# A change to a kernel

A Trainium2 kernel in raw Bass. Each change is traced through the code before it is run; then its result is given, and at the end why.

## The inputs

From the reference program:

~~~python
D_MODEL = 2048
BATCH = 1
SEQ = 256
DEPTH = 2
D_CONV = 512
D_HGRN = 768
D_RET = 768
D_MIX = D_CONV + D_HGRN + D_RET
CONV_WIDTH = 31
HGRN_HEAD_DIM = 128
HGRN_HEADS = D_HGRN // HGRN_HEAD_DIM
RET_HEAD_DIM = 128
RET_HEADS = D_RET // RET_HEAD_DIM
CHUNK = 64
D_FF = 4 * D_MODEL
ROPE_BASE = 10000.0
LN_EPS = 1e-5
DEEPNORM_ALPHA = (2.0 * DEPTH) ** 0.25
DEEPNORM_BETA = (8.0 * DEPTH) ** -0.25
SPLITS = (D_CONV, D_CONV,
          D_HGRN, D_HGRN, D_HGRN, D_HGRN,
          D_RET, D_RET, D_RET, D_RET)
D_IN = sum(SPLITS)
HEAD_DIM = 128
GRID_W = 64
NA_HEADS = 6
NA_WIN_H = 8
NA_WIN_W = 16
DN_HEADS = 6
DN_CONV = 5
DN_CHUNK = 64
MEM_HEADS = 4
MEM_LEN = 256
DIFF_HEADS = 6
DIFF_VDIM = 2 * HEAD_DIM
Q_BLOCK = 128
ROPE_THETA = 10000.0
EPS = 1e-6
N_EVEN = (DEPTH + 1) // 2
N_ODD = DEPTH // 2
NA_W = NA_HEADS * HEAD_DIM
DN_W = DN_HEADS * HEAD_DIM
MEM_W = MEM_HEADS * HEAD_DIM
DIFF_W = DIFF_HEADS * DIFF_VDIM
MIX_W = NA_W + DN_W + MEM_W
def setup_inputs(seed=0):
    out = dict(first_inputs(seed))
    for name, value in second_inputs(seed + 1).items():
        if name != "x":
            out[name + "_2"] = value
    return out
def setup_inputs(seed=0):
    import zlib
    import numpy as np
    out = dict(_drawn_inputs(seed))
    spreads = {}
    factors = {'b_dw': 5.812,
     'conv_ln_g': 8.0,
     'conv_ln_b': 8.0,
     'hgrn_lb': 8.0,
     'hgrn_norm_g': 8.0,
     'ret_gn_g': 8.0,
     'ret_gn_b': 8.0,
     'mem_norm_g_2': 8.0,
     'na_q_norm_2': 8.0,
     'na_k_norm_2': 8.0,
     'na_rpb_2': 8.0,
     'dn_dt_bias_2': 8.0,
     'dn_out_norm_2': 3.271,
     'e_mem_q_norm_2': 8.0,
     'e_mem_k_norm_2': 8.0,
     'df_q_norm_2': 7.211,
     'df_k_norm_2': 8.0,
     'df_subln_2': 12.714,
     'o_mem_q_norm_2': 8.0,
     'o_mem_k_norm_2': 8.0}
    for name, (base, spread) in spreads.items():
        noise = np.random.default_rng([zlib.crc32(name.encode()), seed]).standard_normal(out[name].shape)
        drawn = base * np.exp(spread * noise) if base else spread * noise
        out[name] = __import__('jax').numpy.asarray(drawn.astype(out[name].dtype))
    for name, factor in factors.items():
        out[name] = (out[name] * factor).astype(out[name].dtype)
    return out
~~~

## The kernel

This version passes the check below. Parts that the changes do not touch are left out, as marked.

~~~python
import math
import numpy as np
import concourse.bass as bass
from concourse import mybir
F32 = mybir.dt.float32
F32R = mybir.dt.float32r
I32 = mybir.dt.int32
ACT = mybir.ActivationFunctionType
ALU = mybir.AluOpType
AX_X = mybir.AxisListType.X
P = 128
SEQ = 256
TT = SEQ // P
D = 2048
KT = D // P
NC = 512
# ... lines 17 to 24 left out
D_IN = 2 * CONV_C + 8 * HW
# ... lines 26 to 28 left out
BLOCKS = 8
KB = KT // BLOCKS
AHEAD = 6
# ... lines 32 to 79 left out
def set_up(nc, dram, out):
# ... lines 81 to 83 left out
    def sb(name, address, shape, dtype=F32):
        size = 4 * int(np.prod(shape[1:]))
        return nc.alloc_sbuf_tensor_at("sb_" + name, shape, dtype, offset=base + address)
# ... lines 87 to 91 left out
    k.sb, k.sb_small = sb, small
    K = 1024
# ... lines 94 to 98 left out
    k.a_hi = sb("a_hi", 80 * K, [P, KT, SEQ], F32R)
    k.a_lo = sb("a_lo", 96 * K, [P, KT, SEQ], F32R)
    k.scratch = 80 * K
    k.p0 = 112 * K
# ... lines 103 to 110 stand in the diff
    k.small, k.small_end = t0 + 2 * K, t0 + 4 * K
    k.stats = small("stats", [P, TT, D // NC, 6])
    k.mv = small("mv", [P, TT, 2])
    k.rstd = small("rstd", [P, TT])
# ... lines 115 to 127 left out
    k.ps_unit = nc.alloc_psum_tensor("ps_unit", [P, 2, TT, NC], F32)
    k.ps = nc.alloc_psum_tensor("ps_mix", [P, 4, NC], F32)
    def count(*names):
        return (Count(nc.alloc_semaphore(name)) for name in names)
# ... lines 132 to 135 left out
    k.count, k.later, k.taken_over = count, later, []
    k.raw_ready = [nc.alloc_semaphore(f"raw_ready{j}") for j in range(BLOCKS)]
    k.hi_ready = nc.alloc_semaphore("hi_ready")
    k.lo_ready = nc.alloc_semaphore("lo_ready")
# ... lines 140 to 147 stand in the diff
    k.stats_units = 0
    k.consts_in, k.row_in, k.eps_set, k.turn_source = count("consts_in", "row_in", "eps_set", "turn_source")
    k.x_in = [Count(nc.alloc_semaphore(f"x_in{c}")) for c in range(D // NC)]
# ... lines 151 to 155 left out
def sp_units(sp, k, weights, units, column=0):
    first = k.block0["sp"]
    k.block0["sp"] += units * BLOCKS
    with sp.Fori(0, units // 2) as i:
        for s in range(2):
            sp_unit(sp, k, weights, 0, i * (2 * BLOCKS) + first, s, i * (2 * NC) + (column + s * NC))
def sp_first_units(sp, k, x, weights):
    w = weights.rearrange("(kt p) n -> p kt n", p=P)
    for c in range(CONV_UNITS * BLOCKS):
        j, at = c % BLOCKS, c // BLOCKS * NC
        if c % 2 == 0 and c // 2 < D // NC:
            cols = slice(c // 2 * NC, (c // 2 + 1) * NC)
# ... lines 168 to 170 left out
    k.block0["sp"] += CONV_UNITS * BLOCKS
def sp_even_out(sp, k, weights):
    first = k.block0["sp"]
    k.block0["sp"] += OUT_UNITS * BLOCKS
    w = weights.rearrange("(kt p) n -> p kt n", p=P)
    for c in range(OUT_UNITS * BLOCKS):
        j, at = c % BLOCKS, c // BLOCKS * NC
        kt = KB * j
# ... lines 179 to 186 left out
def act_split(act, k, b0, c):
    j = c % BLOCKS
    act.wait_ge(k.raw_ready[j], b0 * 2 + 16 * (c // BLOCKS + 1))
    k.nc.scalar.activation(k.w_hi[:, j], k.raw[:, j], ACT.Copy).then_inc(k.hi_ready, 1)
def dve_split(dve, k, b0, c):
    j = c % BLOCKS
    dve.wait_ge(k.hi_ready, b0 + (c + 1))
    k.nc.vector.tensor_tensor(k.w_lo[:, j], k.raw[:, j], k.w_hi[:, j].bitcast(F32), ALU.subtract).then_inc(k.lo_ready, 1)
def pe_block(pe, k, b0, c, hi, lo, tiles=range(TT)):
    s, j = c // BLOCKS % 2, c % BLOCKS
    if 0 in tiles:
        if j == 0:
            pe.wait_ge(k.evacuated, b0 + (c + BLOCKS))
        pe.wait_ge(k.lo_ready, b0 + (c + 1))
    for n in range(KB):
        kt = KB * j + n
        for t in tiles:
            tokens = slice(t * P, (t + 1) * P)
            acc = k.ps_unit[:, s, t, :]
# ... lines 206 to 214 left out
def seam_bank(k, n):
    t, c = SEAM_BANKS[n]
    part = slice(4 * c, 4 * c + 4), slice(t * P, (t + 1) * P)
    return k.ps[:, n % 4, :].rearrange("p (a s) -> p a s", a=4), k.a_hi[:, part[0], part[1]], k.a_lo[:, part[0], part[1]]
def pe_seam_bank(pe, k, tile, n):
    t, c = SEAM_BANKS[n]
    pe.wait_ge(*k.turn_source.next("pe"))
    if n >= 4:
        pe.wait_ge(*k.turn_lo.next("pe bank"))
    for x in range(4):
        last = k.nc.tensor.transpose(k.ps[:, n % 4, x * P:(x + 1) * P], tile(4 * c + x, t), k.ident)
# ... lines 226 to 231 left out
        last = pe_block(pe, k, b0, c0 + j, hi, lo, (0,))
# ... lines 233 to 238 left out
def pe_seam_first(pe, k, b0, tile):
# ... lines 240 to 253 left out
    k.turn_lo.next("pe bank", 4)
def act_seam_bank(act, k, n):
    bank, hi, _ = seam_bank(k, n)
    act.wait_ge(*k.turned.next("act"))
    k.nc.scalar.activation(hi, bank, ACT.Copy).then_inc(*k.turn_hi.up())
# ... lines 259 to 269 left out
def dve_seam_bank(dve, k, n):
    bank, hi, lo = seam_bank(k, n)
    dve.wait_ge(*k.turn_hi.next("dve"))
    k.nc.vector.tensor_tensor(lo, bank, hi.bitcast(F32), ALU.subtract).then_inc(*k.turn_lo.up())
def dve_seam(dve, k, b0, u, chunk, norm):
    c0 = (u + 1) * BLOCKS
    def statistics(t):
        cols = slice(chunk * NC, (chunk + 1) * NC)
# ... lines 278 to 282 left out
        ins = add_residual(k, x, k.ps_unit[:, u % 2, t], norm.scale)
# ... lines 284 to 286 left out
        else:
            ins.then_inc(k.evacuated, BLOCKS)
            dve.wait_ge(k.evacuated, b0 + (u + 3) * BLOCKS)
# ... lines 290 to 312 left out
class LayerNorm:
# ... lines 314 to 317 left out
    def columns(self, dve, k, tile, chunks):
# ... lines 319 to 323 left out
        parts = [(t, slice(c * NC, (c + 1) * NC)) for c in chunks for t in tiles]
        for t, cols in parts:
            last = v.scalar_tensor_tensor(k.x[:, t, cols], k.x[:, t, cols], k.mv[:, t, 0:1], k.gain[:, cols],
                                          ALU.subtract, ALU.mult)
# ... lines 328 to 335 left out
class RootMeanSquare:
# ... lines 337 to 343 left out
    def columns(self, dve, k, tile, chunks):
# ... lines 345 to 352 left out
        for c in chunks:
            cols = slice(c * NC, (c + 1) * NC)
# ... lines 355 to 367 left out
def pe_out_units(pe, k, mixed, tile):
    first = k.block0["pe"]
    k.block0["pe"] += OUT_UNITS * BLOCKS
    pe_turn_start(pe, k, mixed)
    for c in range((OUT_UNITS - 1) * BLOCKS):
# ... lines 373 to 375 left out
    pe_seam_last(pe, k, first, OUT_UNITS - 1, k.a_hi, k.a_lo, tile)
def pe_even_out(pe, k, mixed, tile):
    first = k.block0["pe"]
    k.block0["pe"] += OUT_UNITS * BLOCKS
    pe.wait_ge(*k.dn_qs_kept.next("pe", TT))
    for c in range((OUT_UNITS - 1) * BLOCKS):
        for g in {0: (0, 1, 2), 1: (3,), 2: (4,), 4: (5,), 5: (6, 7)}.get(c, ()):
            if g < EVEN_EARLY:
                if g >= 2:
                    pe.wait_ge(*k.turn_lo.next("pe bank"))
# ... lines 386 to 394 left out
    k.turn_lo.next("pe bank", 5)
    pe_seam_last(pe, k, first, OUT_UNITS - 1, k.a_hi, k.a_lo, tile)
def pe_pair_after_seam(pe, k, tile):
    first = k.block0["pe"]
    k.block0["pe"] += 2 * BLOCKS
# ... lines 400 to 402 left out
def act_out_units(act, k, root):
    first = k.block0["act"]
    k.block0["act"] += OUT_UNITS * BLOCKS
    for c in range(AHEAD, OUT_UNITS * BLOCKS + SEAM - 1):
        act_split(act, k, first, c)
    act_seam(act, k, first, OUT_UNITS * BLOCKS, root)
def dve_out_units(dve, k, norm):
    first = k.block0["dve"]
    k.block0["dve"] += OUT_UNITS * BLOCKS
    k.stats_units += OUT_UNITS
    for u in range(OUT_UNITS - 1):
        for c in range(AHEAD, AHEAD + BLOCKS):
            if c == AHEAD + BLOCKS - 1:
                residual(dve, k, first, u, u, norm.scale)
            dve_split(dve, k, first, u * BLOCKS + c)
    last = OUT_UNITS - 1
    for c in range(AHEAD, BLOCKS + SEAM - 1):
        dve_split(dve, k, first, last * BLOCKS + c)
    dve_seam(dve, k, first, last, last, norm)
def pe_first_units(pe, k, tile):
    first = k.block0["pe"]
    k.block0["pe"] += CONV_UNITS * BLOCKS
# ... lines 425 to 430 left out
    k.turn_lo.next("pe bank", 4)
def pe_units(pe, k, units, tile=None):
    first = k.block0["pe"]
    k.block0["pe"] += units * BLOCKS
# ... lines 435 to 443 left out
    if pairs:
        with pe.Fori(0, pairs) as i:
            for c in range(2 * BLOCKS):
                pe_block(pe, k, i * (2 * BLOCKS) + first, c, k.a_hi, k.a_lo)
def split_units(eng, k, who, split, units, take=None, last=False):
    first = k.block0[who]
    k.block0[who] += units * BLOCKS
    pairs = units // 2
    def pair(b0, i, ending):
        for s in range(2):
            for c in range(AHEAD, AHEAD + BLOCKS):
                if take and c == AHEAD + BLOCKS - 1:
# ... lines 456 to 459 left out
    if loops:
        with eng.Fori(0, loops) as i:
# ... lines 462 to 466 left out
class Meanwhile:
    def __init__(self, eng, k, who, block, units, take=None):
        self.eng, self.k, self.block, self.take = eng, k, block, take
        self.ahead = 0 if who == "pe" else AHEAD
        self.first = k.block0[who]
        k.block0[who] += units * BLOCKS
        self.done, self.blocks = 0, units * BLOCKS
# ... lines 474 to 491 left out
    def evacuated(self, units):
        return self.k.evacuated, 2 * BLOCKS + self.first + units * BLOCKS
def wait_unit(eng, k, b0, s):
    eng.wait_ge(k.block_done, b0 + (s + 2) * BLOCKS)
def act_take_proj(act, k, column=0):
    def take(b0, s, i):
        wait_unit(act, k, b0, s)
        k.nc.scalar.activation(k.proj[:, :, bass.ds(i * (2 * NC) + (column + s * NC), NC)], k.ps_unit[:, s],
                               ACT.Copy).then_inc(k.evacuated, BLOCKS)
# ... lines 501 to 509 left out
def residual(dve, k, b0, u, chunk, scale=None):
    wait_unit(dve, k, b0, u)
    cols = bass.ds(chunk * NC, NC)
    add_residual(k, k.x[:, :, cols], k.ps_unit[:, u % 2], scale).then_inc(k.evacuated, BLOCKS)
    dve.wait_ge(k.evacuated, b0 + (u + 3) * BLOCKS)
    for t in range(TT):
        last = k.nc.vector.bn_stats(k.stats[:, t, bass.ds(chunk, 1), :].rearrange("p c s -> p (c s)"), k.x[:, t, cols])
    last.then_inc(k.stats_ready, 1)
def pe_turn_bank(pe, k, tile, g, bank=None):
    if bank is None:
        pe.wait_ge(*k.turn_source.next("pe"))
        if g >= 4:
            pe.wait_ge(*k.turn_lo.next("pe bank"))
        bank = k.ps[:, g % 4, :]
    bank = bank.rearrange("p (a s) -> p a s", a=KB)
    for n in range(KB):
        for t in range(TT):
            last = k.nc.tensor.transpose(bank[:, n, t * P:(t + 1) * P], tile(KB * g + n, t), k.ident)
# ... lines 528 to 531 left out
def pe_turn_step(pe, k, tile, j):
# ... lines 533 to 535 left out
    if j == BLOCKS - 1:
        k.turn_lo.next("pe bank", 4)
def pe_turn_end(pe, k):
    pe.wait_ge(*k.turn_lo.next("pe", BLOCKS))
    k.turn_lo.next("pe bank", 4)
def act_turn_bank(act, k, g, bank=None):
    act.wait_ge(*k.turned.next("act"))
    bank = k.ps[:, g % 4, :] if bank is None else bank
    k.nc.scalar.activation(k.a_hi[:, KB * g:KB * (g + 1), :],
                           bank.rearrange("p (a s) -> p a s", a=KB), ACT.Copy).then_inc(*k.turn_hi.up())
# ... lines 546 to 548 left out
def dve_turn_bank(dve, k, g, bank=None):
    dve.wait_ge(*k.turn_hi.next("dve"))
    part = slice(KB * g, KB * (g + 1))
    bank = k.ps[:, g % 4, :] if bank is None else bank
    k.nc.vector.tensor_tensor(k.a_lo[:, part, :], bank.rearrange("p (a s) -> p a s", a=KB),
                              k.a_hi[:, part, :].bitcast(F32), ALU.subtract).then_inc(*k.turn_lo.up())
# ... lines 555 to 568 left out
def dve_layer_norm(dve, k, units, done, run=no_blocks, after=no_step):
# ... lines 570 to 573 left out
        last = v.bn_aggr(k.mv[:, t, :], k.stats[:, t].rearrange("p c s -> p (c s)"))
# ... lines 575 to 580 left out
    for c in range(D // NC):
        cols = slice(c * NC, (c + 1) * NC)
        for t in range(TT):
            last = v.scalar_tensor_tensor(k.x[:, t, cols], k.x[:, t, cols], k.mv[:, t, 0:1], k.gain[:, cols],
                                          ALU.subtract, ALU.mult)
# ... lines 586 to 600 left out
def act_scale_residual(act, k, j):
    t, c = divmod(j, D // NC)
    part = k.x[:, t, c * NC:(c + 1) * NC]
    ins = k.nc.scalar.activation(part, part, ACT.Copy, scale=ALPHA)
    if j == BLOCKS - 1:
# ... lines 606 to 611 stand in the diff
    w2_groups = w2.rearrange("(q kt p) n -> p q kt n", kt=KT, p=P)
    w1_rows = w1.rearrange("(kt p) n -> p kt n", p=P)
    with sp.Fori(0, FF_GROUPS) as q:
        b0 = q * (FF_UNITS * BLOCKS) + first
# ... lines 616 to 621 stand in the diff
                    src = w2_groups[:, bass.ds(q, 1), rows, (u - 4) * NC:(u - 3) * NC].rearrange("p q kt n -> p (q kt) n")
                sp.wait_ge(k.block_done, b0 + (u * BLOCKS + j + 1))
                sp.dma_start(k.raw[:, j], src).then_inc(k.raw_ready[j], 16)
def pe_feed_forward(pe, k, layer, tile, between=None, after=None):
# ... lines 626 to 640 stand in the diff
        for u in range(FF_UNITS):
            hi, lo = (k.a_hi, k.a_lo) if u < 4 else (k.f_hi, k.f_lo)
            if g0 == 0 and u == 0:
                pe_seam_first(pe, k, b0, tile)
                continue
            if after and g0 == FF_GROUPS - 1 and u == FF_UNITS - 1:
                pe_seam_last(pe, k, b0, u, hi, lo, after)
                continue
# ... lines 649 to 656 stand in the diff
                    between(u, j)
                pe_block(pe, k, b0, u * BLOCKS + j, hi, lo)
# ... lines 659 to 666 stand in the diff
    done = layer * FF_GROUPS * 4
    def group(q, between=None, root=None):
        b0 = q * (FF_UNITS * BLOCKS) + first
        n = q * 4 + done
        for u in range(FF_UNITS):
            for j in range(AHEAD, AHEAD + 4):
# ... lines 673 to 682 stand in the diff
                continue
            for j in range(AHEAD + 4, AHEAD + 8):
# ... lines 685 to 694 stand in the diff
    group(0, scale)
# ... lines 696 to 713 stand in the diff
    done = layer * FF_GROUPS * 4
    scaled = k.x_scaled.next("dve")
    if norm:
        k.stats_units += FF_GROUPS * OUT_UNITS
# ... lines 718 to 733 stand in the diff
                continue
            for j in range(AHEAD + 4, AHEAD + 8):
                if u >= 4 and j == AHEAD + 7:
                    if u == 4:
                        dve.wait_ge(*scaled)
                    residual(dve, k, b0, u, u - 4)
# ... lines 740 to 745 stand in the diff
CA, CG = 0, CONV_C
HQ, HF, HI, HG = (2 * CONV_C + n * HW for n in range(4))
RQ, RK, RV, RG = (2 * CONV_C + (4 + n) * HW for n in range(4))
# ... lines 749 to 759 left out
def first_buffers(k):
    K = 1024
# ... lines 762 to 784 left out
    k.mem_gain = k.sb("mem_gain", k.p0 + 48 * K, [P, D])
# ... lines 786 to 814 left out
def in_halves(buffer):
    return buffer[:].rearrange("p (x n) -> p x n", x=2)
# ... lines 817 to 824 left out
def dve_positions(dve, k):
# ... lines 826 to 832 left out
        last = v.tensor_scalar(k.cos[:, t, :], k.inv_freq[:], k.pos_f[:, t:t + 1], None, ALU.mult)
# ... lines 834 to 837 left out
    step(v.tensor_scalar(k.turns[:], k.turns[:], near, None, ALU.subtract))
    first, second = 6.28125, 2029 / 2.0 ** 20
    for part in (first, second, 2 * math.pi - first - second):
        step(v.scalar_tensor_tensor(k.cos[:], k.turns[:], -part, k.cos[:], ALU.mult, ALU.add))
# ... lines 842 to 864 left out
    for t, first, end in ((0, 0, 4), (1, 4, LEVELS)):
        to = k.proj[:, t, CG:CG + (end - first) * P].rearrange("p (n i) -> p n i", n=end - first)
        pool.dma_start(to, masks[:, first:end, :]).then_inc(*k.h_mask_in.up(16))
def act_conv(act, k, l, run):
    a = k.nc.scalar
    act.wait_ge(*run.evacuated(0))
# ... lines 871 to 881 left out
def pe_conv(pe, k, l, run):
    run(4)
    pe.wait_ge(*k.conv_rows_in.next("pe", 32))
    for c in range(4):
        last = k.nc.tensor.transpose(k.ps[:, 0, c * 32:(c + 1) * 32], k.conv_rows[:, c * P:(c + 1) * P],
                                     k.ident[0:CONV_W + 1, 0:CONV_W + 1])
    last.then_inc(*k.conv_weights.up())
    pe.wait_ge(*k.conv_gated.next("pe"))
    for c in range(4):
        for t in range(TT):
            last = k.nc.tensor.transpose(k.ps[:, 1 + c // 2, (c % 2) * SEQ + t * P:(c % 2) * SEQ + (t + 1) * P],
                                         k.proj[:, t, CA + c * P:CA + (c + 1) * P], k.ident)
# ... lines 894 to 900 left out
    for t in range(TT):
        for c in range(4):
            last = k.nc.tensor.transpose(k.ps[:, 1 + t, c * P:(c + 1) * P], k.conv_y[:, c, t * P:(t + 1) * P], k.ident)
    last.then_inc(*k.conv_back.up())
def dve_conv(dve, k, l, run):
# ... lines 906 to 917 left out
    sem, done = k.conv_tap.now()
# ... lines 919 to 935 left out
        last = v.bn_aggr(k.conv_mv[:, t, :], k.conv_stats[:, t, :])
# ... lines 937 to 939 left out
    for t in range(TT):
        v.scalar_tensor_tensor(k.proj[:, t, CA:CA + CONV_C], k.ps[:, 1 + t, :], k.conv_mv[:, t, 0:1], k.conv_gain[:],
                               ALU.subtract, ALU.mult).then_inc(*k.dve_step.up())
# ... lines 943 to 948 left out
        last = v.scalar_tensor_tensor(y, y, k.conv_rstd[:, t:t + 1], k.conv_shift[:], ALU.mult, ALU.add)
    last.then_inc(*k.conv_linear.up())
def hgrn_turn(k, at):
    for h in range(HEADS):
        for t in range(TT):
            last = k.nc.tensor.transpose(k.ps[:, h // 2, (h % 2) * SEQ + t * P:(h % 2) * SEQ + (t + 1) * P],
                                         k.proj[:, t, at + h * P:at + (h + 1) * P], k.ident)
    return last
def pe_hgrn_gates(pe, k, l, run):
    if l:
        pe.wait_ge(*k.h_lb_in.next("pe", 16))
        for h in range(HEADS):
            last = k.nc.tensor.transpose(k.ps[:, 3, h * DEPTH:(h + 1) * DEPTH], k.h_lb_rows[:, h * P:(h + 1) * P],
                                         k.ident[0:DEPTH, 0:DEPTH])
        last.then_inc(*k.h_lbT.up())
    pe.wait_ge(*run.evacuated(3))
    hgrn_turn(k, HF).then_inc(*k.h_fT.up())
def pe_hgrn(pe, k, l, run):
# ... lines 967 to 989 left out
    pe.wait_ge(*run.evacuated(5))
    for t in range(TT):
        for h in range(HEADS):
            o = scores[:, t * HEADS + h, :]
            v = slice(HI + h * HD, HI + (h + 1) * HD)
# ... lines 995 to 1027 left out
def act_hgrn(act, k, l, run):
    a = k.nc.scalar
    act.wait_ge(*run.evacuated(2))
# ... lines 1031 to 1038 left out
    act.wait_ge(*run.evacuated(6))
# ... lines 1040 to 1047 left out
def pool_hgrn(pool, k):
    g = k.nc.gpsimd
    pool.wait_ge(*k.h_cumulated.next("pool"))
    for level in range(LEVELS + 1):
# ... lines 1052 to 1058 left out
        g.tensor_tensor(d[:, :, 0, :], middle, c[:, :, 0, :], ALU.subtract)
        if level == LEVELS:
            last = g.tensor_copy(d[:, :, 1, :], c[:, :, 1, :])
        else:
            last = g.tensor_tensor(d[:, :, 1, :], c[:, :, 1, :], middle, ALU.subtract)
# ... lines 1064 to 1071 left out
def dve_hgrn_gates(dve, k, l, tap):
# ... lines 1073 to 1078 left out
    if tap == 22:
# ... lines 1080 to 1082 left out
        if l:
            dve.wait_ge(*k.h_lbT.next("dve"))
            step(v.tensor_copy(k.h_lb[:], k.ps[:, 3, 0:HEADS * DEPTH].rearrange("p (h n) -> p h n", h=HEADS)))
            v.tensor_tensor(delta, k.h_lb[:, :, 1], k.h_lb[:, :, 0], ALU.subtract).then_inc(*k.h_lb_log.up())
    elif tap == 26:
        dve.wait_ge(*k.h_f_read.now())
        dve.wait_ge(*k.h_softplus.next("dve"))
        step(v.tensor_tensor(k.h_lf[:], k.h_lf[:], k.h_d1[:], ALU.subtract))
    elif tap == 27:
        v.scalar_tensor_tensor(k.h_k, k.h_k, -1.0, in_halves(k.h_d1), ALU.mult, ALU.subtract).then_inc(*k.h_kx.up())
        if l:
            dve.wait_ge(*k.h_softplus.next("dve"))
            v.scalar_tensor_tensor(log_lb, delta, 0.0, work, ALU.min, ALU.subtract)
# ... lines 1096 to 1169 left out
        last = v.tensor_tensor(yt, yt, k.h_ms[:, t * HEADS:(t + 1) * HEADS].unsqueeze(2).to_broadcast([P, HEADS, HD]),
                               ALU.mult)
# ... lines 1172 to 1193 left out
        last = g.tensor_tensor(x2, x2, w1, ALU.add)
        step(last)
def pool_retention(pool, k, l):
# ... lines 1197 to 1199 left out
    pool.wait_ge(k.evacuated, 2 * BLOCKS + k.block0["pool"] + RV // NC * BLOCKS)
    pool_rotate(pool, k, RQ)
    pool.sem_inc(*k.r_roped.up())
    pool_rotate(pool, k, RK)
    pool.sem_inc(*k.r_key_roped.up())
# ... lines 1205 to 1208 left out
def pe_retention(pe, k, l, run):
    tensor = k.nc.tensor
    def turn(at, bank):
        for p in range(HEADS // 2):
            for x in range(2):
                for t in range(TT):
                    last = tensor.transpose(k.ps[:, (bank + p) % 4, x * SEQ + t * P:x * SEQ + (t + 1) * P],
                                            pairs_at(k.proj, at)(p)[:, t, x * HD:(x + 1) * HD], k.ident)
        return last
# ... lines 1218 to 1220 left out
    turn(RQ, 0).then_inc(*k.r_qT.up())
# ... lines 1222 to 1224 left out
    turn(RK, 3).then_inc(*k.r_kT.up())
# ... lines 1226 to 1238 left out
    pe.wait_ge(*run.evacuated((RG - HQ + NC - 1) // NC))
# ... lines 1240 to 1250 left out
def act_retention(act, k, l, run):
# ... lines 1252 to 1267 left out
    act.wait_ge(*run.evacuated(run.blocks // BLOCKS))
    a.activation(rg, rg, ACT.Silu).then_inc(*k.r_gate.up())
def dve_retention(dve, k, l, run):
# ... lines 1271 to 1288 left out
        last = v.bn_stats(k.r_stats[:, n, :], o[:, n, :])
    step(last)
    for n in range(TT * HEADS):
        last = v.bn_aggr(k.r_mv[:, n, :], k.r_stats[:, n, :])
# ... lines 1293 to 1303 left out
    dve.sem_inc(*k.turn_source.up(BLOCKS - HEADS // 2))
# ... lines 1305 to 1318 left out
MW = MEM_HEADS * HD
# ... lines 1320 to 1323 left out
DIRS = 2 * HEADS
# ... lines 1325 to 1335 left out
    K = 1024
# ... lines 1337 to 1459 left out
        last = k.nc.scalar.activation(junk[:, t, :], src[:, t, :], ACT.Square, accum_out=k.ss[:, t, 0:1])
# ... lines 1461 to 1469 left out
        last = v.bn_aggr(k.mv[:, t, :], k.stats[:, t].rearrange("p c s -> p (c s)"))
# ... lines 1471 to 1541 left out
    for kt in range(KT):
        k.nc.tensor.matmul(out, k.gw_hi[:, kt, :], k.a_hi[:, kt, :], start=kt == 0, stop=False)
        k.nc.tensor.matmul(out, k.gw_lo[:, kt, :], k.a_hi[:, kt, :], start=False, stop=False)
        last = k.nc.tensor.matmul(out, k.gw_hi[:, kt, :], k.a_lo[:, kt, :], start=False, stop=kt == KT - 1)
# ... lines 1546 to 1549 left out
        last = k.nc.tensor.transpose(k.ps[:, t, 0:DN_GATES], k.gate_rows[:, t * P:(t + 1) * P],
                                     k.ident[0:DN_GATES, 0:DN_GATES])
    last.then_inc(*k.gates_done.up())
def act_gate_split(act, k):
    act.wait_ge(*k.gw_in.next("act", 16))
    k.nc.scalar.activation(k.gw_hi[:], k.gw_raw[:], ACT.Copy).then_inc(*k.gw_hi_ready.up())
# ... lines 1556 to 1565 left out
def act_take_columns(act, k, columns):
    def take(b0, s, i):
        wait_unit(act, k, b0, s)
        at = columns[2 * i + s]
        k.nc.scalar.activation(k.proj[:, :, at:at + NC], k.ps_unit[:, s], ACT.Copy).then_inc(k.evacuated, BLOCKS)
    return take
def act_take_memory(act, k):
    def take(b0, s, i):
        wait_unit(act, k, b0, s)
        k.nc.scalar.activation(k.kv[:, :, bass.ds(i * (2 * NC) + s * NC, NC)], k.ps_unit[:, s],
                               ACT.Copy).then_inc(k.evacuated, BLOCKS)
    return take
def pe_attention(pe, k, maps, arrays, run=no_blocks, apart=0):
    tensor = k.nc.tensor
    _, att_e, att_t = arrays
    def turn(n):
        pe.wait_ge(*k.at_e.next("pe"))
        if n >= 1:
            pe.wait_ge(*k.at_c.next("pe free"))
        for t in range(TT):
            for kt in range(TT):
                last = tensor.transpose(k.ps[:, 2, kt * SEQ + t * P:kt * SEQ + (t + 1) * P],
                                        att_e[:, n % 2, t, kt * P:(kt + 1) * P], k.ident)
        last.then_inc(*k.at_t.up())
# ... lines 1590 to 1669 left out
    last = bias[:, :, :, GRID - 1:]
    return bass.AP(last.tensor, last.offset, [list(step) for step in last.ap[:-1]] + [[-1, GRID]])
# ... lines 1672 to 1719 left out
def act_root(act, k, first, n):
    act.wait_ge(*k.act_step.now())
    part = k.head_ss[:, :, first:first + n]
    k.nc.scalar.activation(part, part, ACT.Sqrt, scale=1.0 / HD, bias=k.eps[:, 1:2]).then_inc(*k.heads_rooted.up())
def dve_divide(dve, k, first, n):
    dve.wait_ge(*k.heads_rooted.next("dve"))
    part = k.head_ss[:, :, first:first + n]
    k.nc.vector.reciprocal(part, part).then_inc(*k.dve_step.up())
# ... lines 1728 to 1732 left out
def act_even_inputs(act, k, run):
# ... lines 1734 to 1737 left out
    act.wait_ge(*run.evacuated(0))
# ... lines 1739 to 1750 left out
    def keep(group, to):
        act.wait_ge(*k.dn_turned.next("act"))
        a.activation(to, k.ps[:, group % 4, :].rearrange("p (a s) -> p a s", a=2), ACT.Copy).then_inc(*k.dn_turn_kept.up())
    for part in range(3):
# ... lines 1755 to 1760 left out
        if part == 1:
            act.wait_ge(*run.evacuated(2))
# ... lines 1763 to 1774 left out
        last = a.activation(k.dn_sq[:, t, :], k.proj[:, t, DQ:DQ + 2 * HW], ACT.Square)
# ... lines 1776 to 1780 left out
    act.wait_ge(*run.evacuated(5))
# ... lines 1782 to 1786 left out
    act.wait_ge(*run.evacuated(7))
# ... lines 1788 to 1791 left out
def pe_even_inputs(pe, k, run):
# ... lines 1793 to 1799 left out
        last = tensor.transpose(k.ps[:, 3, c * DN_TAPS:(c + 1) * DN_TAPS], k.dn_rows[:, c * P:(c + 1) * P],
                                k.ident[0:DN_TAPS, 0:DN_TAPS])
    last.then_inc(*k.dn_wT.up())
    pe.wait_ge(*run.evacuated(0))
    run(1)
    groups = 0
    def turn(tile):
        nonlocal groups
        if groups >= 4:
            pe.wait_ge(*k.dn_turn_kept.next("pe"))
        for x in range(2):
            for y in range(2):
                last = tensor.transpose(k.ps[:, groups % 4, x * SEQ + y * P:x * SEQ + (y + 1) * P], tile(x, y), k.ident)
        last.then_inc(*k.dn_turned.up())
        groups += 1
    for part in range(3):
# ... lines 1816 to 1837 left out
    tensor.transpose(k.ps[:, 0, 0:4], k.gain_rows[:], k.ident[0:4, 0:4]).then_inc(*k.att_gainT.up())
    run.rest()
def dve_even_inputs(dve, k, run):
# ... lines 1841 to 1854 left out
    v.tensor_tensor(k.dn_beta[:], k.dn_x[:, :, 0:DIRS], k.dn_sp[:, :, 0:DIRS], ALU.subtract).then_inc(*k.dn_lnb.up())
# ... lines 1856 to 1863 left out
    sem, done = k.dn_tap.now()
    for part in range(3):
        run(6 + THIRD * part - run.done)
        dve.wait_ge(*k.dn_turn_kept.next("dve", 6 if part else 3))
        for tap in range(DN_TAPS):
            for x in range(HEADS):
# ... lines 1870 to 1873 left out
                else:
                    dve.wait_ge(sem, done + HEADS * (DN_TAPS * part + tap - 1) + x + 1)
# ... lines 1876 to 1879 left out
        if part == 0:
            dve.wait_ge(*k.dn_cums.next("dve"))
            sums = k.ps[:, 3, 0:4 * DIRS].rearrange("p (t x n) -> p t x n", t=TT, x=2)
            v.tensor_copy(k.dn_cum[:], sums[:, :, 0, :])
            step(v.tensor_copy(k.dn_total[:], sums[:, :, 1, :]))
            v.tensor_tensor(k.dn_tail[:], k.dn_total[:], k.dn_cum[:], ALU.subtract).then_inc(*k.dn_cum_kept.up())
# ... lines 1886 to 1891 left out
        last = v.tensor_reduce(k.head_ss[:, t, 0:DIRS], k.dn_sq[:, t, :].rearrange("p (n e) -> p n e", n=DIRS), AX_X, ALU.add)
# ... lines 1893 to 1898 left out
        last = scale_heads(k, k.proj, DQ, DIRS, 0, t)
# ... lines 1900 to 1904 left out
        last = v.tensor_scalar(k.att_gain[:, n:n + 1], k.att_gain[:, n:n + 1], k.att_gain[:, n + 1:n + 2], HD ** -0.5,
                               ALU.mult, ALU.mult)
# ... lines 1907 to 1912 left out
        last = scale_heads(k, k.proj, MQ, MEM_HEADS, E_MQ, t)
# ... lines 1914 to 1939 left out
def pe_even_attention(pe, k):
    pe.wait_ge(*k.att_scaled.next("pe"))
    for n, (_, src, h, gain) in enumerate(even_pairs(k)):
        if n == 4:
            pe.wait_ge(k.evacuated, 2 * BLOCKS + k.block0["pe"])
# ... lines 1945 to 2000 left out
    for t, first, end in ((0, 0, 4), (1, 4, LEVELS)):
# ... lines 2002 to 2005 left out
        last = g.tensor_tensor(gate, gate, k.dn_norm[:].unsqueeze(1).to_broadcast([P, HEADS, HD]), ALU.mult)
# ... lines 2007 to 2017 left out
def act_delta(act, k, run):
    a = k.nc.scalar
    for g in range(HEADS):
        act.wait_ge(*k.dn_qkT.next("act"))
        at = 2 * g % HEADS
        a.activation(k.dn_t[:, 2 * g // HEADS, at:at + 2, :], unit_banks(k)[:, g % 4, :].rearrange("p (a s) -> p a s", a=2),
                     ACT.Copy).then_inc(*k.dn_qkT_kept.up())
    for t in range(TT):
        act.wait_ge(*k.dn_rel.next("act"))
        a.activation(k.dn_dec[t][:], k.dn_dec[t][:], ACT.Exp).then_inc(*k.dn_decay.up())
        a.activation(k.dn_rows_t[:, t], k.ident.unsqueeze(1).to_broadcast([P, DIRS, P]), ACT.Copy).then_inc(*k.dn_unit.up())
    banks = 0
    inverse = (k.dn_inv, k.dn_inv2)
    for n, t in LEVEL_ORDER:
        if n < LEVELS - 1:
            for g in range(3):
                act.wait_ge(*k.dn_m_done.next("act"))
                a.activation(k.dn_m[:, 4 * g:4 * g + 4, :], bank_of(k, banks), ACT.Copy).then_inc(*k.dn_m_kept.up())
                banks += 1
            banks += 3
        if n > 0:
            for g in range(3):
                act.wait_ge(*k.dn_it_done.next("act"))
                a.activation(inverse[t][:, 4 * g:4 * g + 4, :], bank_of(k, banks), ACT.Copy).then_inc(*k.dn_it_kept.up())
                banks += 1
    for d in range(2):
        act.wait_ge(*k.dn_s_done.next("act"))
        a.activation(k.dn_state[:, dirs(d), :], direction(unit_banks(k), d), ACT.Copy).then_inc(*k.dn_s_kept.up())
# ... lines 2046 to 2100 left out
    def group(count, kept, g, left, right, turn=False):
# ... lines 2102 to 2169 left out
def dve_delta(dve, k, run):
# ... lines 2171 to 2200 left out
    for n, t in LEVEL_ORDER:
        if n < LEVELS - 1:
            banks += 3
            for g in range(3):
                dve.wait_ge(*k.dn_up_done.next("dve"))
                part = k.dn_rows_t[:, t, 4 * g:4 * g + 4, :]
                v.tensor_tensor(part, part, bank_of(k, banks), ALU.add).then_inc(*k.dn_rows_kept.up())
# ... lines 2208 to 2273 left out
def odd_mem_maps(k):
    def cols(buffer, at):
        return lambda t: buffer[:, t, at:at + HD]
# ... lines 2277 to 2289 left out
def rotate_in_place(own, k, which, at, step, tiles=range(TT), run=no_blocks):
    for t in tiles:
# ... lines 2292 to 2301 left out
        own.tensor_tensor(x1, x1, w0, ALU.subtract)
        last = own.tensor_tensor(x2, x2, w1, ALU.add)
# ... lines 2304 to 2314 left out
def act_keep_turned(act, k, run, pairs, n):
    for p in range(n):
        act.wait_ge(*k.o_turned.next("act"))
        bank = (k.o_turn_kept.made - k.o_turn_kept.first) % 4
        k.nc.scalar.activation(pairs(p), k.ps[:, bank, :].rearrange("p (a s) -> p a s", a=2), ACT.Copy)\
            .then_inc(*k.o_turn_kept.up())
        run(p % 2)
def act_odd_attention(act, k, run):
    a = k.nc.scalar
    run(2)
    act.wait_ge(*run.evacuated(0))
# ... lines 2326 to 2337 left out
    act.wait_ge(*run.evacuated(3))
# ... lines 2339 to 2343 left out
    act.wait_ge(*run.evacuated(6))
# ... lines 2345 to 2350 left out
    for n in range(HEADS + 2):
# ... lines 2352 to 2362 left out
        if 1 <= n <= HEADS:
# ... lines 2364 to 2366 left out
            a.activation(k.att_t[:, (n - 1) % 2], k.ps[:, 2, :].rearrange("p (a s) -> p a s", a=TT), ACT.Copy)\
# ... lines 2368 to 2379 left out
    act.wait_ge(*run.evacuated(12))
# ... lines 2381 to 2383 left out
def pe_turn_pairs(pe, k, run, pairs, n):
    for p in range(n):
# ... lines 2386 to 2388 left out
        for x in range(2):
            for t in range(TT):
                last = k.nc.tensor.transpose(k.ps[:, g % 4, x * SEQ + t * P:x * SEQ + (t + 1) * P],
                                             pairs(p)[:, t, x * HD:(x + 1) * HD], k.ident)
        last.then_inc(*k.o_turned.up())
        run(p % 2)
def pe_odd_attention(pe, k, run):
# ... lines 2396 to 2411 left out
    for n in range(HEADS + 2):
# ... lines 2413 to 2421 left out
        if 1 <= n <= HEADS:
# ... lines 2423 to 2425 left out
            for t in range(TT):
                for kt in range(TT):
                    last = tensor.transpose(k.ps[:, 2, kt * SEQ + t * P:kt * SEQ + (t + 1) * P],
                                            k.att_e[:, (n - 1) % 2, t, kt * P:(kt + 1) * P], k.ident)
            last.then_inc(*k.d_t.up())
        if n >= 2:
            h = n - 2
            if h == 0:
                pe.wait_ge(*run.evacuated(9))
# ... lines 2435 to 2445 left out
def dve_odd_attention(dve, k, run):
# ... lines 2447 to 2454 left out
    for which in range(2):
        for n, (x, part) in enumerate(((0, 0), (1, 1), (1, 0), (0, 1))):
            gain = k.o_gain[:, which, part * HALF:(part + 1) * HALF].unsqueeze(1).to_broadcast([P, TT, HALF])
# ... lines 2458 to 2467 left out
        last = scale_heads(k, k.proj, MQ, MEM_HEADS, SS_MQ, t)
# ... lines 2469 to 2471 left out
        last = v.tensor_tensor(mem_q, mem_q, k.o_mem_gain[:].unsqueeze(1).to_broadcast([P, MEM_HEADS, HD]), ALU.mult)
    last.then_inc(*k.o_queries.up())
    dve.wait_ge(*k.o_lam_exp.next("dve"))
    step(v.tensor_tensor(k.lam[:, 2:3], k.lam[:, 0:1], k.lam[:, 1:2], ALU.subtract))
# ... lines 2476 to 2492 left out
    for n in range(HEADS + 2):
        run(2)
        if 1 <= n <= HEADS:
# ... lines 2496 to 2503 left out
            for t in range(TT):
                last = v.scalar_tensor_tensor(e0[:, t, :], e0[:, t, :], k.att_sum[:, m, t:t + 1], e1[:, t, :],
                                              ALU.mult, ALU.subtract)
# ... lines 2507 to 2522 left out
    for h in range(HEADS):
        if h % 2 == 0:
            dve.wait_ge(*k.o_gate_done.next("dve"))
        cols = slice(h * 2 * HD, (h + 1) * 2 * HD)
# ... lines 2527 to 2536 left out
IN_UNITS, OUT_UNITS, MEM_UNITS = D_IN // NC, D // NC, 4 * MW // NC
ODD_UNITS = 4 * DIFF_W // NC
DELTA_UNITS = 4 * HW // NC
FIRST_SUMS = DEPTH * (OUT_UNITS + FF_GROUPS * OUT_UNITS)
# ... lines 2541 to 2543 left out
def rows_tile(buffer):
    return lambda kt, t: buffer[:, t, kt * P:(kt + 1) * P]
def tokens(ap):
    return ap.rearrange("(t p) d -> p t d", p=P)
def two_blocks_kernel(nc, dram, out):
# ... lines 2549 to 2552 left out
    with nc.Block() as block:
        @block.sync
        def _(sp):
            sp.dma_start(k.square[:], d["c_square"].rearrange("p (a b) -> p a b", a=4)).then_inc(*k.consts_in.up(16))
            sp_first_units(sp, k, d["x"][0], d["w_in"][0])
            for l in range(DEPTH):
                if l == 0:
                    sp_units(sp, k, d["w_in"][l], IN_UNITS - CONV_UNITS, CONV_UNITS * NC)
                else:
                    sp_units(sp, k, d["w_in"][l], IN_UNITS)
                sp_units(sp, k, d["w_out"][l], OUT_UNITS)
# ... lines 2564 to 2567 left out
            for at in EVEN_COLUMNS:
                sp_unit(sp, k, d["e_w_in_2"][0], 0, k.block0["sp"], 0, at if at < MQ else at + W_MEM - MQ)
                k.block0["sp"] += BLOCKS
            sp_even_out(sp, k, d["e_w_out_2"][0])
            sp_units(sp, k, d["o_w_in_2"][0], IN_UNITS - ODD_UNITS, MQ)
            sp_units(sp, k, d["o_w_in_2"][0], ODD_UNITS)
            sp_units(sp, k, d["o_w_out_2"][0], OUT_UNITS)
            for c in range(OUT_UNITS):
                sp.wait_ge(k.stats_ready, FIRST_SUMS + OUT_UNITS + c + 1)
                cols = slice(c * NC, (c + 1) * NC)
                sp.dma_start(tokens(k.out[0])[:, :, cols], k.x[:, :, cols]).then_inc(*k.stored.up(16))
# ... lines 2579 to 2585 stand in the diff
                pool.dma_start(k.pos_i[:], d["positions"].rearrange("a (t p) -> p (a t)", p=P)).then_inc(*k.pos_in.up(16))
            pool.dma_start(k.inv_freq[:], d["c_inv_freq"][0].partition_broadcast(P)).then_inc(*k.pos_in.up(16))
            for l in range(DEPTH):
                if l:
# ... lines 2590 to 2593 left out
                pool.wait_ge(*k.turned.next("pool", BLOCKS if l else 2 * BLOCKS))
                pool_rows(pool, k, d["ln1_g"][l], d["ln1_b"][l])
                pool.wait_ge(*k.turned.next("pool", BLOCKS))
                pool_rows(pool, k, d["ln2_g"][l], d["ln2_b"][l])
# ... lines 2598 to 2605 stand in the diff
                gates = d["e_w_in_2"][0].rearrange("(kt p) n -> p kt n", p=P)[:, :, W_GATES:W_GATES + DN_GATES]
                pool.dma_start(k.gw_raw[:], gates).then_inc(*k.gw_in.up(16))
            pool.wait_ge(*k.turned.next("pool", 2 * BLOCKS))
            pool_even_rows(pool, k)
# ... lines 2610 to 2616 left out
        def _(act):
            for c in range(AHEAD):
                act_split(act, k, 0, c)
                act_turn_bank(act, k, c)
            for g in range(AHEAD, BLOCKS):
                act_turn_bank(act, k, g)
            act.wait_ge(*k.eps_set.next("act"))
            for l in range(DEPTH):
                split_units(act, k, "act", act_split, CONV_UNITS, act_take_proj(act, k))
                run = Meanwhile(act, k, "act", act_split, IN_UNITS - CONV_UNITS, act_take_proj(act, k, HQ))
# ... lines 2627 to 2648 left out
            run = Meanwhile(act, k, "act", act_split, IN_UNITS - DELTA_UNITS, act_take_columns(act, k, EVEN_COLUMNS))
# ... lines 2650 to 2653 left out
            split_units(act, k, "act", act_split, IN_UNITS - ODD_UNITS, act_take_proj(act, k, MQ))
            act_odd_attention(act, k, Meanwhile(act, k, "act", act_split, ODD_UNITS, act_take_proj(act, k)))
            act_turn(act, k)
            split_units(act, k, "act", act_split, OUT_UNITS, last=True)
        @block.vector
        def _(dve):
            dve.sem_inc(k.evacuated, 2 * BLOCKS)
            dve.sem_inc(k.f_lo_ready, 2)
            dve.wait_ge(*k.consts_in.next("dve", 16))
            for g in range(BLOCKS):
                if g % 2 == 0:
                    dve.wait_ge(*k.x_in[g // 2].next("dve", 16))
                    dve.sem_inc(*k.turn_source.up(2))
                if g < AHEAD:
                    dve_split(dve, k, 0, g)
                dve_turn_bank(dve, k, g)
            for l in range(DEPTH):
                split_units(dve, k, "dve", dve_split, CONV_UNITS)
                run = Meanwhile(dve, k, "dve", dve_split, IN_UNITS - CONV_UNITS)
# ... lines 2673 to 2684 left out
            dve_layer_norm(dve, k, FF_GROUPS * OUT_UNITS, k.normed, run)
# ... lines 2686 to 2694 left out
            run = Meanwhile(dve, k, "dve", dve_split, IN_UNITS - DELTA_UNITS)
# ... lines 2696 to 2699 left out
            split_units(dve, k, "dve", dve_split, IN_UNITS - ODD_UNITS)
            dve_odd_attention(dve, k, Meanwhile(dve, k, "dve", dve_split, ODD_UNITS))
            dve_turn(dve, k)
            split_units(dve, k, "dve", dve_split, OUT_UNITS, dve_take_residual(dve, k), last=True)
# ... lines 2704 to 2710 stand in the diff
                    pe_first_units(pe, k, x_tile(k))
                else:
                    pe_pair_after_seam(pe, k, x_tile(k))
                run = Meanwhile(pe, k, "pe", pe_block, IN_UNITS - CONV_UNITS)
# ... lines 2715 to 2726 left out
            pe_even_inputs(pe, k, Meanwhile(pe, k, "pe", pe_block, IN_UNITS - DELTA_UNITS))
# ... lines 2728 to 2732 left out
            pe_units(pe, k, OUT_UNITS, odd_mix_tile(k))
# ... lines 2734 to 2753 left out
~~~

## The check

Each version is built for the chip and then run in the instruction-level simulator with its race detector on. The run must end, and the outputs must be finite and agree with the reference within bounds. A version can fail by a data race, a semaphore race, a deadlock, NaN or inf, wrong values, a read of memory that it has not written, or a refusal by the build. The simulator fills memory that was never written with NaN and refuses most reads of bytes that still belong to an earlier tile.

## Change 1, to the kernel above

~~~diff
--- before.py
+++ after.py
@@ -103,8 +103,8 @@
     k.proj = sb("proj", k.p0, [P, TT, D_IN])
     k.f_hi = sb("f_hi", k.p0, [P, KT, SEQ], F32R)
     k.f_lo = sb("f_lo", k.p0 + 16 * K, [P, KT, SEQ], F32R)
-    k.relu = sb("relu", k.p0 + 32 * K, [P, 2, TT, NC])
-    k.relu2 = sb("relu2", k.p0 + 40 * K, [P, 2, TT, NC])
+    k.f_out = sb("f_out", k.p0 + 32 * K, [P, 2, TT * NC])
+    k.f_in = sb("f_in", k.p0 + 40 * K, [P, 2, TT * NC])
     t0 = 168 * K
     k.square = sb("square", t0, [P, 4, P])
     k.ident, k.tri, k.tri_t, k.ones = (k.square[:, n, :] for n in range(4))
@@ -140,8 +140,8 @@
     k.block_done = nc.alloc_semaphore("block_done")
     k.evacuated = nc.alloc_semaphore("evacuated")
     k.block0 = dict.fromkeys(("sp", "act", "dve", "pe", "pool"), 0)
+    k.f_moved = [nc.alloc_semaphore(f"f_moved{u}") for u in range(4)]
     k.relu2_ready = nc.alloc_semaphore("relu2_ready")
-    k.f_turned = nc.alloc_semaphore("f_turned")
     k.f_lo_ready = nc.alloc_semaphore("f_lo_ready")
     k.f_hi_ready = nc.alloc_semaphore("f_hi_ready")
     k.stats_ready = nc.alloc_semaphore("stats_ready")
@@ -606,6 +606,17 @@
         ins.then_inc(*k.x_scaled.up())
 FF_GROUPS = D_FF // D
 FF_UNITS = 2 * (D // NC)
+SQ = 32
+def turned_square(k, u, a, b):
+    part = TT * NC // 4
+    return k.f_out[a * SQ:(a + 1) * SQ, u % 2, b * part:(b + 1) * part]
+def moved_square(k, u, a, b):
+    part = TT * NC // 4
+    return k.f_in[b * SQ:(b + 1) * SQ, u % 2, a * part:(a + 1) * part]
+def feature_rows(k, u, t):
+    return k.f_out[:, u % 2, :].rearrange("p (a t m j) -> p t m a j", a=4, t=TT, m=4)[:, t]
+def feature_tokens(buffer, u, t):
+    return buffer[:, 4 * u:4 * u + 4, t * P:(t + 1) * P].rearrange("p m (a j) -> p m a j", a=4)
 def sp_feed_forward(sp, k, w1, w2):
     first = k.block0["sp"]
     k.block0["sp"] += FF_GROUPS * FF_UNITS * BLOCKS
@@ -616,6 +627,11 @@
         for u in range(FF_UNITS):
             for j in range(BLOCKS):
                 rows = slice(KB * j, KB * (j + 1))
+                if 2 <= u <= 5 and j == 0:
+                    sp.wait_ge(k.evacuated, b0 + (u + 1) * BLOCKS)
+                    for a in range(4):
+                        for b in range(4):
+                            sp.dma_start(moved_square(k, u - 2, a, b), turned_square(k, u - 2, a, b))                                .then_inc(k.f_moved[u - 2], 16)
                 if u < 4:
                     src = w1_rows[:, rows, bass.ds(q * D + u * NC, NC)]
                 else:
@@ -626,15 +642,6 @@
     first = k.block0["pe"]
     k.block0["pe"] += FF_GROUPS * FF_UNITS * BLOCKS
     done = layer * FF_GROUPS * 4
-    def turn(n, u):
-        pe.wait_ge(k.relu2_ready, n + (u + 3))
-        pe.wait_ge(k.f_lo_ready, n + (u + 1))
-        for kt in range(4):
-            bank = k.ps[:, 2 * (u % 2) + kt // 2, :].rearrange("p (a s) -> p a s", a=2)
-            for t in range(TT):
-                last = k.nc.tensor.transpose(bank[:, kt % 2, t * P:(t + 1) * P],
-                                             k.relu2[:, u % 2, t, kt * P:(kt + 1) * P], k.ident)
-        last.then_inc(k.f_turned, 1)
     def group(q, g0, between=None):
         b0 = q * (FF_UNITS * BLOCKS) + (first + g0 * FF_UNITS * BLOCKS)
         n = q * 4 + (done + g0 * 4)
@@ -649,8 +656,6 @@
             for j in range(BLOCKS):
                 if u == 4 and j == 0:
                     pe.wait_ge(k.f_lo_ready, n + 5)
-                if j == 4 and 1 <= u <= 4:
-                    turn(n, u - 1)
                 if u == 4 and j == 6:
                     pe.wait_ge(k.f_lo_ready, n + 6)
                 if between:
@@ -659,8 +664,6 @@
     group(0, 0)
     for q in range(1, FF_GROUPS):
         group(0, q, between if q == FF_GROUPS - 1 else None)
-def turned_unit(k, u):
-    return k.ps[:, 2 * (u % 2):2 * (u % 2) + 2, :].rearrange("p b (a s) -> p (b a) s", a=2)
 def act_feed_forward(act, k, layer, between=None, root=None):
     first = k.block0["act"]
     k.block0["act"] += FF_GROUPS * FF_UNITS * BLOCKS
@@ -673,10 +676,6 @@
                 act_split(act, k, b0, u * BLOCKS + j)
                 if between:
                     between(u, j - AHEAD)
-            if 1 <= u <= 4:
-                act.wait_ge(k.f_turned, n + (u + 2))
-                k.nc.scalar.activation(k.f_hi[:, 4 * (u - 1):4 * u, :], turned_unit(k, u - 1),
-                                       ACT.Copy).then_inc(k.f_hi_ready, 1)
             if root and u == FF_UNITS - 1:
                 act_split(act, k, b0, u * BLOCKS + AHEAD + 4)
                 act_seam(act, k, b0, FF_UNITS * BLOCKS, root)
@@ -685,10 +684,11 @@
                 act_split(act, k, b0, u * BLOCKS + j)
                 if between:
                     between(u, j - AHEAD)
-            if u < 4:
-                wait_unit(act, k, b0, u)
-                act.wait_ge(k.relu2_ready, n + (u + 1))
-                k.nc.scalar.activation(k.relu[:, u % 2], k.ps_unit[:, u % 2], ACT.Relu).then_inc(k.evacuated, BLOCKS)
+                if 1 <= u <= 4 and j == AHEAD + 4:
+                    act.wait_ge(k.relu2_ready, n + u)
+                    for t in range(TT):
+                        last = k.nc.scalar.activation(feature_tokens(k.f_hi, u - 1, t), feature_rows(k, u - 1, t), ACT.Copy)
+                    last.then_inc(k.f_hi_ready, 1)
     def scale(u, j):
         if u == 1:
             act_scale_residual(act, k, j)
@@ -696,18 +696,6 @@
     with act.Fori(1, FF_GROUPS - 1) as q:
         group(q)
     group(FF_GROUPS - 1, between, root)
-def pool_feed_forward(pool, k, layer):
-    first = k.block0["pool"]
-    k.block0["pool"] += FF_GROUPS * FF_UNITS * BLOCKS
-    done = layer * FF_GROUPS * 4
-    with pool.Fori(0, FF_GROUPS) as q:
-        b0 = q * (FF_UNITS * BLOCKS) + first
-        n = q * 4 + done
-        for u in range(4):
-            pool.wait_ge(k.evacuated, b0 + (u + 3) * BLOCKS)
-            pool.wait_ge(k.f_turned, n + (u + 1))
-            k.nc.gpsimd.tensor_tensor(k.relu2[:, u % 2], k.relu[:, u % 2], k.relu[:, u % 2],
-                                      ALU.mult).then_inc(k.relu2_ready, 1)
 def dve_feed_forward(dve, k, layer, between=None, norm=None):
     first = k.block0["dve"]
     k.block0["dve"] += FF_GROUPS * FF_UNITS * BLOCKS
@@ -718,16 +706,17 @@
     def group(q, between=None, norm=None):
         b0 = q * (FF_UNITS * BLOCKS) + first
         n = q * 4 + done
+        m = q * 256 + layer * FF_GROUPS * 256
         for u in range(FF_UNITS):
             for j in range(AHEAD, AHEAD + 4):
                 dve_split(dve, k, b0, u * BLOCKS + j)
                 if between:
                     between(u, j - AHEAD)
             if 1 <= u <= 4:
-                dve.wait_ge(k.f_hi_ready, n + u)
-                part = slice(4 * (u - 1), 4 * u)
-                k.nc.vector.tensor_tensor(k.f_lo[:, part, :], turned_unit(k, u - 1), k.f_hi[:, part, :].bitcast(F32),
-                                          ALU.subtract).then_inc(k.f_lo_ready, 1)
+                dve.wait_ge(k.f_moved[u - 1], m + 256)
+                sums = k.f_in[:, (u - 1) % 2, :]
+                k.nc.vector.scalar_tensor_tensor(k.f_out[:, (u - 1) % 2, :], sums, 0.0, sums, ALU.max, ALU.mult)\
+                    .then_inc(k.relu2_ready, 1)
             if norm and u == FF_UNITS - 1:
                 dve_split(dve, k, b0, u * BLOCKS + AHEAD + 4)
                 dve_seam(dve, k, b0, u, u - 4, norm)
@@ -740,6 +729,20 @@
                 dve_split(dve, k, b0, u * BLOCKS + j)
                 if between:
                     between(u, j - AHEAD)
+                if 1 <= u <= 4 and j == AHEAD + 4:
+                    dve.wait_ge(k.f_hi_ready, n + u)
+                    for t in range(TT):
+                        last = k.nc.vector.tensor_tensor(feature_tokens(k.f_lo, u - 1, t), feature_rows(k, u - 1, t),
+                                                         feature_tokens(k.f_hi, u - 1, t).bitcast(F32), ALU.subtract)
+                    last.then_inc(k.f_lo_ready, 1)
+            if u < 4:
+                wait_unit(dve, k, b0, u)
+                dve.wait_ge(k.f_lo_ready, n + (u + 1))
+                for t in range(TT):
+                    out = k.f_out[:, u % 2, :].rearrange("p (b t m j) -> p t b m j", b=4, t=TT, m=4)[:, t]
+                    sums = k.ps_unit[:, u % 2, t, :].rearrange("p (m b j) -> p b m j", m=4, b=4)
+                    last = k.nc.vector.transpose(out, sums)
+                last.then_inc(k.evacuated, BLOCKS)
     with dve.Fori(0, FF_GROUPS - 1) as q:
         group(q)
     group(FF_GROUPS - 1, between, norm)
@@ -2579,7 +2582,6 @@
             sp.wait_ge(*k.stored.now())
         @block.gpsimd
         def _(pool):
-            pool.sem_inc(k.relu2_ready, 2)
             nc.gpsimd.memset(k.eps[:, 0:1], LN_EPS)
             nc.gpsimd.memset(k.eps[:, 1:2], EPS).then_inc(*k.eps_set.up())
             with nc.allow_non_contiguous_dma(reason="positions"):
@@ -2598,8 +2600,7 @@
                 if l == DEPTH - 1:
                     pool.dma_start(k.mem[:], tokens(d["mem_2"][0])).then_inc(*k.mem_in.up(16))
                     pool.dma_start(k.mem_gain[:], d["mem_norm_g_2"].partition_broadcast(P)).then_inc(*k.mem_in.up(16))
-                k.block0["pool"] += (IN_UNITS + OUT_UNITS) * BLOCKS
-                pool_feed_forward(pool, k, l)
+                k.block0["pool"] += (IN_UNITS + OUT_UNITS + FF_GROUPS * FF_UNITS) * BLOCKS
             pool.wait_ge(*k.normed.next("pool", BLOCKS))
             pool_rows(pool, k, d["e_ln_g_2"][0])
             with nc.allow_non_contiguous_dma(reason="24 columns"):
@@ -2704,7 +2705,6 @@
         @block.tensor
         def _(pe):
             pe.sem_inc(k.block_done, BLOCKS)
-            pe.sem_inc(k.f_turned, 2)
             pe.wait_ge(*k.consts_in.next("pe", 16))
             for l in range(DEPTH):
                 if l == 0:
~~~

### Trace

1. Hunks in order.
- `set_up`: `k.relu`, `k.relu2` (`[P, 2, TT, NC]`) become `k.f_out` at p0+32K and `k.f_in` at p0+40K, `[P, 2, TT * NC]`, the same 8 KiB each.
- Semaphores: `f_turned` goes, four `f_moved[u]` come.
- New helpers: `turned_square`, `moved_square`, `feature_rows`, `feature_tokens`.
- `sp_feed_forward`: for u = 2..5 at j = 0, a wait on `evacuated`, then 16 DMAs SBUF to SBUF.
- `pe_feed_forward`: the PE transposes into `k.ps` go.
- `act_feed_forward`: the Relu evacuation goes; the `f_hi` copy now reads `f_out` at j = AHEAD+4.
- `pool_feed_forward` goes; its `block0` advance is kept.
- `dve_feed_forward`: squaring relu, `f_lo` subtraction, 32x32 transposes from PSUM that raise `evacuated`.
- Start: `relu2_ready` +2 on Pool and `f_turned` +2 on PE go; `f_lo_ready` +2 on DVE stays.

2. Layout. The DVE transpose works on 32x32 blocks in a partition's quadrant. Token is t*128 + a*32 + i, feature in the unit is m*128 + b*32 + j. Input for t: `sums[p, b, m, j]` with p = (a,i). Output `f_out` is `(b t m j)`, viewed as `t b m j`. After block transposition `f_out[a*32+j', b, t, m, i']` holds token (t,a,i'), feature (m,b,j'). `turned_square(a,b)` takes partitions a and columns b*256..(b+1)*256, which is [t, m, i']. It goes to `f_in` partitions b, columns a*256. So `f_in[b*32+j', a, t, m, i']` is token (t,a,i'), feature (m, b*32+j'). `feature_rows` splits `(a t m j)` and gives `[p, m, a, j]` for t; `feature_tokens` writes `f_hi[p, 4u+m, t*128 + a*32+j]`. Partition b*32+j' of kt = 4u+m is feature m*128+b*32+j'. The values are placed correctly, given the transpose works per 32-element run of the access pattern.

3. Transpose operands. Each call carries 128 x 512 fp32, `[P, 4, 4, 32]`, input in one PSUM bank, output in SBUF with the same order b, m, j. The output strides are b: 256, m: 32, j: 1; b and m do not merge, m and j do, so it is a 3-D pattern counting the partition. The input has b: 32, m: 128, j: 1, which is 4-D. The skill page "VectorE: DVE Perf Modes" gives the DVE a 32x32 block transpose and measures it on bf16; it states no refusal for fp32 or PSUM input. The skill does not say whether this pattern is accepted. The shapes of input and output agree: `p t b m j` at t and `p b m j`.

4. `feature_rows`: `f_out` strides a: 256, t: 128, m: 32, j: 1, indexed at t and ordered m, a, j: `[P, 4, 4, 32]`. `feature_tokens`: m: 256, a: 32, j: 1, the same shape. The DVE subtraction has two SBUF inputs, both from partition 0, so the quadrant hang of the same page does not arise. `scalar_tensor_tensor` computes max(s,0)*s, which equals relu(s) squared for finite s. Its inputs `f_in` and output `f_out` are disjoint.

5. Counts in `evacuated`. DVE starts it at 2*BLOCKS = 16. A unit's evacuation brings it to b0 + 16 + 8(u+1) = b0 + (u+3)*8. SP at loop u moves unit u-2 and needs (u-2+3)*8 = (u+1)*8: `sp.wait_ge(k.evacuated, b0 + (u + 1) * BLOCKS)`. It agrees for u = 2..5, units 0..3. Who increments? Formerly ACT with Relu; now DVE after the last transpose. Only `last` carries the increment, and t = 0 precedes it on the same DVE queue, which is strict FIFO. This follows the same form as `residual`'s final bn_stats.

6. `f_moved`. One unit's 16 DMAs each add 16, so 256 per group; `m = q * 256 + layer * FF_GROUPS * 256`. Layer 0 group 0 waits 256; q = 1 waits 512; layer 1 q = 0 waits FF_GROUPS*256 + 256 = 1280 with FF_GROUPS = 4. Layer 1 q = 3 ends at 2048. In `dve.Fori(0, FF_GROUPS - 1)` the q is a register value and the last call passes 3. All 16 DMAs are in one sum, and only the full count is waited for, so the sum is sound if the next group's DMAs cannot start before the wait is met. Group q+1's unit u needs evacuation after DVE has passed the earlier wait, so no mixing occurs. Each u has its own semaphore, so units do not mix either.

7. Buffer reuse. `f_out[:, u%2]` is written by the transpose of unit u, moved to `f_in`, rewritten by the squaring, read by ACT for `f_hi` and by DVE for `f_lo`. Transpose of unit u waits `f_lo_ready >= n + u + 1`. With the start value 2, completion of unit v gives n + v + 3. For u = 2, n + 3 is unit 0's `f_lo`, which followed `f_hi` through the wait `n + u`. So unit 2's overwrite is after every reader of slot 0. For u = 0, n + 1 is unit 2 of the previous group: total 4 per group plus 2, n + 1 = (n-4) + 2 + 3. Good. `f_in` slot 0 written by unit 2's DMA: after unit 2's evacuation, which follows unit 0's squaring in DVE order, itself waited for through `relu2_ready` by ACT. Good.

8. `relu2_ready`. The initial +2 is removed. ACT waits `n + u` for u = 1..4, the squaring of unit u-1 gives n + u. At group 0, u = 1: 1. Agreed. `f_hi_ready` after unit u-1 is n + u, and DVE waits `n + u`. Agreed. The squaring against the DMA reads of `f_out`: `dve.wait_ge(k.f_moved[u - 1], m + 256)` covers all 16 DMAs, reads included.

9. `f_hi` overwrite. ACT's write of `f_hi` unit 0 in group q+1 must come after PE's use in group q's units 4..7. Formerly ACT waited on `f_turned`, reached after PE was in unit 1 of the new group. Now: ACT waits `relu2_ready`, which follows `f_moved`, which follows the DVE transpose after `wait_unit(dve, k, b0, u)`, that is PE's `block_done` for unit 0 of the new group. PE matmuls finish in order, so group q's blocks are done. `f_lo` follows in the same way. Closed.

10. Deadlock over stages. DVE in loop u does splits c = u*8+6..9, waits `f_moved[u-1]`, then splits to u*8+13, the `f_lo` step at j = 10, then evacuates u. At u = 1: `f_moved[0]` is issued by SP at loop u = 2, j = 0, that is after it has issued DMA for unit 1 j = 7. But SP waits before each load: `sp.wait_ge(k.block_done, b0 + (u * BLOCKS + j + 1))`. `block_done` starts at 8, so loading block c = u*8+j needs block c-8 done: for c = 15, block 7 done, value b0 + 16. Block 7 is unit 0's last. SP's loads of unit 1 thus end after PE's block 7, and then `evacuated` for unit 0 follows DVE's transpose after u = 0's splits up to c = 13. Split 13 needs raw 13, loaded after block 5 done. Fine. Then DVE at u = 1 splits 14..17 before waiting. Splits 16 and 17 need raw blocks of unit 2, j = 0 and 1.

11. Continuing: SP at u = 2, j = 0 has `evacuated` from DVE's loop u = 0, issues the moves, then loads c = 16 after block 8 and c = 17 after block 9. Blocks 8 and 9 were split in DVE's loop u = 0 (c = 6..13). So DVE reaches `f_moved[0]` and passes. For u = 2 the pattern repeats: SP at u = 3 needs unit 1, evacuated at the end of DVE's loop 1 after block 15, whose split was c = 15 there.

12. Last trip. PE block 32 waits `n + 5`, units 0..2. Unit 2's `f_lo` comes in DVE's loop u = 3 after split 34, which needs block 26 only. PE block 38 waits `n + 6`; unit 3's `f_lo` comes after split 42, whose load needs block 34 and whose move needs block 31. PE has blocks 32..37 done by then. Blocks j = 0..5 read kt 0..11, units 0..2; j = 6, 7 read unit 3. Closed, no cycle.

13. ACT. The `f_hi` copy for unit u-1 stands after split u*8+10; DVE's squaring needs only split u*8+9, so ACT supplies every `hi_ready` that DVE needs first. DVE's `f_hi` wait comes after its own split u*8+10. No mutual wait.

14. PSUM. The transposes read `ps_unit[:, u % 2, t]` after `wait_unit`; PE returns to that slot only after `evacuated` at c + 8. The removed PE turns free `k.ps` during the group, so no new bank pairing.

15. Pool now runs ahead of the feed forward. `k.block0["pool"]` still advances by the same total, so `pool_retention`'s absolute wait holds. The printed `turned` and `normed` waits gate the row loads that follow. Lines 2590 to 2593 (layer 1's first Pool work) are left out; whether they relied on Pool's place behind the squaring cannot be seen. A load into the `proj` region there would collide with `f_hi`; the printed mask load must in any case follow use of the CG columns.

16. DMA shapes. Both sides are [32, 256], contiguous in the row and stepping one partition in dim 0. The skill page "DMA: Bandwidth & Descriptors" says only the full count of increments shows landed data; each wait is for all 16 x 16. First reads: each `f_in` slot gets 16 squares covering 4 x 4 quadrants and column parts, so nothing unwritten is read.

17. Semaphores: four added, one removed, net three. The core has 256; the allocations are partly left out, so the total cannot be formed.

18. Weighing. Layout, counts, slots and stage order close on the printed lines. The riskiest access is the DMA from `f_out` to `f_in` against the in-place return, closed by `dve.wait_ge(k.f_moved[u - 1], m + 256)` and by `f_lo_ready`'s `n + (u + 1)`. Left open are the acceptance of the 4-D fp32 transpose from PSUM, the unseen Pool lines and the semaphore total. A pass is expected.

Verdict before the run: it passes the check (chance of passing: 75 in 100).

### Result

The version passed the check. It also gave the right result on a Trainium2 chip.

## Why change 1 passed

A near version deadlocked:

~~~text
DeadlockException: Deadlock detected!
simulate(): machine quiescent with 53 timeline(s) still parked — deadlock:
  core 0 I-12953: parked on SemWait { wait: SyncWait { sync_type: semaphore, id: 109, ant_name: Some("lo_ready"), wait_mode: sem_ge_imm, wait_value: Some(155), wait_reg: None }, receive_overhead_ns: 29 }
  core 0 I-129
~~~

From that version to this one:

~~~diff
--- before.py
+++ after.py
@@ -607,5 +607,4 @@
 FF_GROUPS = D_FF // D
 FF_UNITS = 2 * (D // NC)
-MOVE_AT = 2
 SQ = 32
 def turned_square(k, u, a, b):
@@ -629,9 +628,9 @@
             for j in range(BLOCKS):
                 rows = slice(KB * j, KB * (j + 1))
-                if 1 <= u <= 4 and j == MOVE_AT:
-                    sp.wait_ge(k.evacuated, b0 + (u + 2) * BLOCKS)
+                if 2 <= u <= 5 and j == 0:
+                    sp.wait_ge(k.evacuated, b0 + (u + 1) * BLOCKS)
                     for a in range(4):
                         for b in range(4):
-                            sp.dma_start(moved_square(k, u - 1, a, b), turned_square(k, u - 1, a, b))                                .then_inc(k.f_moved[u - 1], 16)
+                            sp.dma_start(moved_square(k, u - 2, a, b), turned_square(k, u - 2, a, b))                                .then_inc(k.f_moved[u - 2], 16)
                 if u < 4:
                     src = w1_rows[:, rows, bass.ds(q * D + u * NC, NC)]
~~~

The easiest place to break is the point where SP stops its weight loads to move a unit. Unit 0 is evacuated by DVE only at the end of loop u = 0, after splits 6..13 (`range(AHEAD + 4, AHEAD + 8)` ends at 13). So block 13 must already be on its way when SP waits for that evacuation. `if 2 <= u <= 5 and j == 0:` with `sp.wait_ge(k.evacuated, b0 + (u + 1) * BLOCKS)` stops SP only after it has issued blocks 0..15. The last of these needs PE block 7, not an evacuation.

The near version stopped at u = 1, `j == MOVE_AT` (2), and waited for b0 + 24, which is unit 0's evacuation. Only blocks 0..9 had been loaded, while DVE needed 10..13 first. SP waited on DVE, DVE on ACT's split, and ACT on SP's load.

The message fits exactly. Layer 0 has 14 input and 4 output units, so b0 = 18 * 8 = 144. `pe.wait_ge(k.lo_ready, b0 + (c + 1))` at c = 10 is 155, the printed wait value. The parked instruction is likely PE's; its engine is not named. The rule comes from the code: an in-order loader must not wait on work that needs its own later loads.

The trace in hindsight. The forecast was right. Steps 10 and 11 decided it: they put the moves after "it has issued DMA for unit 1 j = 7", and blocks 14..17 were traced to PE blocks already split. Recounted: unit v evacuates at b0 + (v + 3) * 8; `f_moved` reaches 1280 for layer 1, q = 0, and 2048 at its end; unit 2's `f_lo` gives n + 5, unit 3's n + 6.

Step 15 rested partly on left-out Pool lines, and step 17 on left-out allocations. The pass settles in this build that the fp32 transpose from PSUM is accepted and correct, that the semaphores suffice, and that no race came from Pool running ahead. The correct chip run supports the first two on hardware.

To carry over. When a DMA that waits on a consumer is put into an in-order queue that also loads that consumer's inputs, list every later load which the consumer must have before it signals, and check that each is issued before the wait.
